# A change to a kernel

A Trainium2 kernel in raw Bass. Each change is traced through the code before it is run; then its result is given, and at the end why.

## The inputs

From the reference program:

~~~python
D_MODEL = 1024
BATCH = 1
SEQ = 256
DEPTH = 2
N_A_LAYERS = DEPTH // 2
N_B_LAYERS = DEPTH - N_A_LAYERS
EPS = 1e-6
NEG_INF = -1e30
ROPE_THETA = 10000.0
GLA_HEADS = 4
GLA_DK = D_MODEL // (2 * GLA_HEADS)
GLA_DV = D_MODEL // GLA_HEADS
GLA_GATE_RANK = 16
GLA_TAU = 16.0
GLA_CHUNK = 64
GLA_IN = 2 * GLA_HEADS * GLA_DK + 2 * GLA_HEADS * GLA_DV + GLA_GATE_RANK
NSA_HEADS = 16
NSA_KV_HEADS = 4
NSA_GROUP = NSA_HEADS // NSA_KV_HEADS
NSA_HEAD_DIM = D_MODEL // NSA_HEADS
CMP_BLOCK = 32
CMP_STRIDE = 16
CMP_HIDDEN = 4 * NSA_HEAD_DIM
SEL_BLOCK = 64
SEL_TOPK = 16
WINDOW = 512
NSA_QCHUNK = 32
NSA_IN = NSA_HEADS * NSA_HEAD_DIM + 3 * NSA_HEADS
NSA_KV_OUT = 6 * NSA_KV_HEADS * NSA_HEAD_DIM
FORCE_SCORE = 1e4
FFN_DIM = 2816
CONV_WIDTH = 3
gather_blocks = jax.vmap(jax.vmap(lambda blocks, ix: blocks[ix]))
DEPTH_2 = 1
CHUNK = 64
N_META = 16
D_MIX = D_MODEL
M_HEADS = 4
M_HEAD_DIM = (D_MIX // 2) // M_HEADS
M_WIDTH = M_HEADS * M_HEAD_DIM
CONV_W = 4
F_HEADS = 8
def setup_inputs(seed=0):
    out = dict(first_inputs(seed))
    for name, value in second_inputs(seed + 1).items():
        if name != "x":
            out[name + "_2"] = value
    return out
def setup_inputs(seed=0):
    import zlib
    import numpy as np
    out = dict(_drawn_inputs(seed))
    spreads = {}
    factors = {'gla_norm': 3.693,
     'kv_norm': 8.0,
     'cmp_pe_k': 8.0,
     'cmp_pe_v': 6.925,
     'norm_mix_2': 4.118,
     'b_igate_2': 64.0,
     'm_out_norm_2': 21.805,
     'f_q_norm_2': 8.0,
     'f_k_norm_2': 8.0,
     'norm_ffn_2': 22.996}
    for name, (base, spread) in spreads.items():
        noise = np.random.default_rng([zlib.crc32(name.encode()), seed]).standard_normal(out[name].shape)
        drawn = base * np.exp(spread * noise) if base else spread * noise
        out[name] = __import__('jax').numpy.asarray(drawn.astype(out[name].dtype))
    for name, factor in factors.items():
        out[name] = (out[name] * factor).astype(out[name].dtype)
    return out
~~~

## The kernel

This version passes the check below. Parts that the changes do not touch are left out, as marked.

~~~python
from contextlib import ExitStack
import numpy as np
import concourse.bass as bass
from concourse import mybir
F32 = mybir.dt.float32
F32R = mybir.dt.float32r
U32 = mybir.dt.uint32
ACT = mybir.ActivationFunctionType
ALU = mybir.AluOpType
AX = mybir.AxisListType
P = 128
D = 1024
KC = D // P
SEQ = 256
# ... lines 15 to 19 left out
GH, GDK, GDV, GC, GSUB = 4, 128, 256, 64, 16
# ... lines 21 to 25 left out
CB, CS = 32, 16
NCMP = (SEQ - CB) // CS + 1
CHID = 4 * ND
FF = 2816
FT = FF // P
# ... lines 31 to 33 left out
PH, PK, PQ = 8, 16, 128
NKEY = 128
RING = 6
HI = 3
def stream_plan():
    plan, at = {}, 0
    def add(name, count):
        nonlocal at
        plan[name] = (at, count)
        at += count
    add("gla_q", 4), add("gla_k", 4), add("gla_v", 8), add("gla_r", 8), add("gla_o", 8)
    add("ffn0", 3 * FT)
    add("nsa_raw", 4), add("nsa_rot_k", 4), add("nsa_q", 8), add("nsa_v", 4), add("cmp_k", 4), add("cmp_v", 4)
    add("nsa_o", 8)
    add("ffn1", 3 * FT)
# ... lines 49 to 55 stand in the diff
    for name, width in (
        ("g_mix0", KC), ("g_ffn0", KC), ("g_kv", KC), ("g_mix1", KC), ("g_ffn1", KC), ("g_mix2", KC), ("g_ffn2", KC),
        ("g_gla", KC), ("b_alpha", GH), ("conv0", 2 * FT * 4), ("conv1", 2 * FT * 4), ("conv_m", 2 * MH * MCONV),
        ("g_m", MH), ("g_fq", 1), ("g_fk", 1), ("b_forget", 1), ("b_input", 1), ("pe_k", CB // 2), ("pe_v", CB // 2),
        ("w2_k", 2 * P), ("w2_v", 2 * ND), ("w_alow", KC * GRANK), ("w_aup", GH * GDK), ("w_gates", KC * 3 * NH),
        ("w_gates2", KC * 36),
    ):
        plan[name] = (at, width)
# ... lines 64 to 66 left out
    plan, at = {}, 0
# ... lines 68 to 72 left out
        plan[name] = (at, width)
        at += width
    return plan, at
def constants():
    plan, width = const_plan()
# ... lines 78 to 85 left out
    turn = np.zeros((P, P))
# ... lines 87 to 106 left out
    put("iota", np.tile(np.arange(P, dtype=np.float32), (P, 1)))
    return c
def build(nc, stream, params, consts, keys, g_final, x_in, meta_in, out, stop=99):
    plan, n_tiles = stream_plan()
# ... lines 111 to 113 left out
    with ctx:
# ... lines 115 to 117 left out
        place = {"end": -(-slab_base // 32) * 32}
        def sb(name, shape, dt=F32):
            place[name] = place["end"]
            place["end"] += -(-4 * int(np.prod(shape[1:])) // 32) * 32
            assert place["end"] <= slab_base + slab_bytes, name
            return nc.alloc_sbuf_tensor_at(name, shape, dt, offset=place[name])
        def over(name, shape, host, at, dt=F32R):
            return nc.alloc_sbuf_tensor_at(name, shape, dt, offset=place[host] + 4 * at)
        def sem(name):
            return ctx.enter_context(nc.semaphore(name))
# ... lines 128 to 131 left out
        xn = sb("xn", [P, KC, L2])
        hT_hi, hT_lo = sb("hT_hi", [P, 2, SEQ], F32R), sb("hT_lo", [P, 2, SEQ], F32R)
        stat = sb("stat", [P, 64])
        arena = sb("arena", [P, NKEY * SEQ])
        ps = ctx.enter_context(nc.psum_tensor("ps", [P, 8, 512], F32))
# ... lines 137 to 142 left out
        def carve(start, *sizes):
            views = []
            for n in sizes:
                views.append(arena[:, start:start + n])
                start += n
            assert start <= NKEY * SEQ, start
            return views, start
        ident, iota = con("ident"), con("iota")
        (qT, kT, z, dec, bcum, qx, qb, ka, kd, kdT, vtok, rtok, att, state, ytok, yT), _ = carve(
            0, 1024, 1024, 1024, 1024, 1024, 1024, 1024, 4096, 1024, 1024, 2048, 2048, 512, 2048, 2048, 2048)
        (xs,), _ = carve(NKEY * SEQ - 3 * D, 3 * D)
        xs = xs.rearrange("p (t n) -> p t n", n=D)
        (cgate, cval, sgate, hfull), _ = carve(0, SEQ, SEQ, SEQ, SEQ)
        ring_lo = over("ring_lo", [P, RING, D], "ring", 0)
        ffn_hi = over("ffn_hi", [P, HI, D], "arena", 6144)
        ffn_w_hi = [ffn_hi[:, s, :] for s in range(HI)]
        ffn_x_hi = over("ffn_x_hi", [P, KC, SEQ], "arena", 9216)
        ffn_x_lo = over("ffn_x_lo", [P, KC, SEQ], "arena", 11264)
        (xkv, cmpraw, raw, rot, shifted, blk, hid, hidT, hvr, kcT, vcr, pc, pcT, vsw, gs, sc_a, sc_b, pt, csc), _ = carve(
            0, 2048, 1024, 3072, 3072, 2048, 1920, 512, 240, 1024, 64, 256, 1024, 1024, 1024, 96, 1024, 512, 1536, 512)
        oT = xkv
        (mqk, mo, fqk, fsq, v2, lin, wts, stm, sfx, bfx, ptf, y2T), _ = carve(
            0, 2176, 1088, 2176, 2176, 3072, 9 * L2, 2560, 2560, 1024, 448, 1280, 2048)
# ... lines 166 to 186 stand in the diff
        x_ready = sem("x_ready")
        sq_done, var_done, sd_done = sem("sq_done"), sem("var_done"), sem("sd_done")
        tok_ready = sem("tok_ready")
        t_done = sem("t_done")
        t_copied = sem("t_copied")
        small_done, fm_free = sem("small_done"), sem("fm_free")
        dve_step, act_step = sem("dve_step"), sem("act_step")
        act_rows = sem("act_rows")
        rot_done, rot_free = sem("rot_done"), sem("rot_free")
        hi_ok, lo_ok = sem("hi_ok"), sem("lo_ok")
        xhi_ok, xlo_ok = sem("xhi_ok"), sem("xlo_ok")
        cnt = {"dve": 0, "act": 0}
        def dlink(dve, ins):
            cnt["dve"] += 1
            ins.then_inc(dve_step, 1)
            dve.wait_ge(dve_step, cnt["dve"])
        def alink(act, ins):
            cnt["act"] += 1
            ins.then_inc(act_step, 1)
            act.wait_ge(act_step, cnt["act"])
        def v3(ap, n):
            return ap.rearrange("p (a n) -> p a n", n=n)
        def bcast(ap, *shape):
            return ap.broadcast_to([ap.shape[0], *shape])
# ... lines 211 to 237 left out
        def dve_norm(dve, name, gain=None):
            n = TILES[name]
            dve.wait_ge(sq_done, NBASE[name] + n)
            nc.vector.tensor_scalar(stat[:, 8:8 + n], stat[:, 0:n], 1.0 / D, EPS, ALU.mult, ALU.add).then_inc(var_done, 1)
# ... lines 242 to 250 left out
        def pe_transpose(pe, name, src, rows_of):
            first, n = TST[name]
            for i in range(n):
                pe.wait_ge(tok_ready, first + i + 1)
# ... lines 255 to 264 left out
        def dve_transpose(dve, name, cols_of, outs):
            first, n = TST[name]
# ... lines 267 to 277 left out
        def t_all(name):
            first, n = TST[name]
# ... lines 280 to 284 left out
        def w_wait(pe, n):
            pe.wait_ge(w_loaded[n % RING], 16 * (n // RING + 1))
# ... lines 287 to 292 left out
        def pe_column(pe, n, rhs, width):
            bank = fm_begin(pe)
# ... lines 295 to 299 left out
            last.then_inc(tile_done, 1)
# ... lines 301 to 304 left out
        def fm_wait(eng, k):
            kind, n = FM[k]
            eng.wait_ge(tile_done if kind == "tile" else small_done, n + 1)
# ... lines 308 to 312 left out
        def rows_wait(eng, name):
            first, n = plan[name]
            eng.wait_ge(tile_done, first + n)
        def pe_rows(pe, first, lhs, banks, n=KC):
            for k in range(n):
                w_wait(pe, first + k)
                for t, pair in enumerate(banks):
                    for half in range(2):
                        a = lhs(k, t)
                        last = nc.tensor.matmul(ps[0:a.shape[1], pair[half], :], a,
                                                ring[:, (first + k) % RING, half * 512:(half + 1) * 512],
                                                start=(k == 0), stop=(k == n - 1))
                last.then_inc(tile_done, 1)
            return last
        ROWB = [(2, 3), (4, 5)]
        def dve_residual(dve, name):
            rows_wait(dve, name)
            for t in range(TT):
                for half in range(2):
# ... lines 332 to 353 stand in the diff
            for c in range(KC):
                nc.tensor.matmul(ps[:, bank, 0:SEQ], w_hi[:, c, :], x_hi[:, c, :], start=(c == 0), stop=False)
                nc.tensor.matmul(ps[:, bank, 0:SEQ], w_hi[:, c, :], x_lo[:, c, :], start=False, stop=False)
                last = nc.tensor.matmul(ps[:, bank, 0:SEQ], w_lo[:, c, :], x_hi[:, c, :], start=False, stop=(c == KC - 1))
            last.then_inc(tile_done, 1)
        def split_rows(name, tile, buf, first, final):
            n = plan[name][0] + tile
            w_hi, w_lo = W_HI[name][tile % HI], ring_lo[:, n % RING, :]
            for t in range(TT):
                h_hi, h_lo = hT_hi[:, buf, t * P:(t + 1) * P], hT_lo[:, buf, t * P:(t + 1) * P]
                for a, w, st, sp_ in ((h_hi, w_hi, first, False), (h_hi, w_lo, False, False), (h_lo, w_hi, False, final)):
                    for half in range(2):
                        last = nc.tensor.matmul(ps[:, ROWB[t][half], :], a, w[:, half * 512:(half + 1) * 512],
                                                start=st, stop=sp_)
            last.then_inc(tile_done, 1)
        def split_hidden(dve, full, buf, step, done):
            nc.vector.tensor_copy(hT_hi[:, buf, :], full).then_inc(dve_step, 1)
            dve.wait_ge(dve_step, step)
            nc.vector.tensor_tensor(hT_lo[:, buf, :], full, hT_hi[:, buf, :].bitcast(F32), ALU.subtract).then_inc(done, 1)
        XCNT = {"ffn0": 1, "ffn1": 2, "ffn2": 3}
        def act_input(act, name, x_hi):
            act.wait_ge(t_copied, t_all(name))
            nc.scalar.activation(x_hi[:, :, :], xn[:, :, 0:SEQ], ACT.Copy).then_inc(xhi_ok, 1)
        def dve_input(dve, name, x_hi, x_lo):
            dve.wait_ge(xhi_ok, XCNT[name])
            nc.vector.tensor_tensor(x_lo[:, :, :], xn[:, :, 0:SEQ], x_hi[:, :, :].bitcast(F32), ALU.subtract).then_inc(xlo_ok, 1)
        abs_ok, ln_ok, dsub_ok, dexp_ok, dmul_ok = (sem(n) for n in ("abs_ok", "ln_ok", "dsub_ok", "dexp_ok", "dmul_ok"))
        att_done, att_ok, kdt_done, kdt_ok = (sem(n) for n in ("att_done", "att_ok", "kdt_done", "kdt_ok"))
        kv_done, state_ok, go_done, osq_ok, ovar_ok, osd_ok = (sem(n) for n in ("kv_done", "state_ok", "go_done", "osq_ok", "ovar_ok", "osd_ok"))
        c0_done, cg_done, cv_done, silu_done, h_ready = (sem(n) for n in ("c0_done", "cg_done", "cv_done", "silu_done", "h_ready"))
        shift_in, blk_ok, hid_ok, ht_done, ht_ok, kc_done, kc_ok, gate_done, gate_ok = (sem(n) for n in (
            "shift_in", "blk_ok", "hid_ok", "ht_done", "ht_ok", "kc_done", "kc_ok", "gate_done", "gate_ok"))
        cs_done, cs_ok, ce_ok, pc_ok, pct_done, pct_ok = (sem(n) for n in ("cs_done", "cs_ok", "ce_ok", "pc_ok", "pct_done", "pct_ok"))
        s_done, max_ok, exp_ok, p_ok, pt_done, pt_ok, pv_done, o_ok = (sem(n) for n in (
            "s_done", "max_ok", "exp_ok", "p_ok", "pt_done", "pt_ok", "pv_done", "o_ok"))
        mc0, msilu_ok, gab_ok, gln_ok, row_ok, col_done, col_ok = (sem(n) for n in (
            "mc0", "msilu_ok", "gab_ok", "gln_ok", "row_ok", "col_done", "col_ok"))
# ... lines 391 to 398 stand in the diff
        if stop != 99:
            last_tile = {1: plan["ffn0"][0], 2: plan["nsa_raw"][0], 3: plan["ffn1"][0], 4: plan["mix_q"][0],
                         5: plan["peer_q"][0], 6: n_tiles}[stop]
        block = ctx.enter_context(nc.Block())
        FM2 = GH * 3 + 1 + 4 + 12
        @block.sync
        def _(sp):
            for s in range(RING):
                sp.dma_start(ring[:, s, :], stream[s]).then_inc(w_loaded[s], 16)
            rounds = last_tile // RING
            with sp.Fori(1, rounds) as i:
                for s in range(RING):
                    sp.wait_ge(tile_done, i * RING + (s + 1 - RING))
                    sp.dma_start(ring[:, s, :], stream[i * RING + s]).then_inc(w_loaded[s], 16)
            for n in range(rounds * RING, last_tile):
                sp.wait_ge(tile_done, n + 1 - RING)
                sp.dma_start(ring[:, n % RING, :], stream[n]).then_inc(w_loaded[n % RING], 16)
# ... lines 416 to 425 left out
        def _(pe):
            def pe_ffn(layer):
                name, h0 = f"ffn{layer}", FT * layer
                def up(tile, bank, need, it=None):
                    split_wait(pe, name, tile, it)
                    if need is not None:
                        pe.wait_ge((cg_done, cv_done)[bank], need)
                    split_columns(name, tile, bank, ffn_x_hi, ffn_x_lo)
                def down(tile, f_par, first, last_f, need, it=None):
                    split_wait(pe, name, tile, it)
                    pe.wait_ge(h_ready, need)
                    split_rows(name, tile, f_par, first, last_f)
                def pair(tile, f, it=None):
                    for s in range(2):
                        need = None
                        if it is not None:
                            need = it * 2 + (h0 + f)
                        elif h0 + f:
                            need = h0 + f
                        up(tile + s, s, need, it)
                pe.wait_ge(xlo_ok, XCNT[name])
# ... lines 447 to 464 left out
            bank = fm_begin(pe)
# ... lines 466 to 472 left out
            for h in range(GH):
                bank = fm_begin(pe)
# ... lines 475 to 548 left out
                    nc.tensor.matmul(ps[:, 6 + (j - 1) % 2, 0:SEQ], con("turn"), rawv[:, j - 1, :],
                                     start=True, stop=True).then_inc(rot_done, 1)
# ... lines 551 to 672 left out
            bank = fm_begin(pe)
# ... lines 674 to 789 left out
            pe.wait_ge(t_copied, t_all("ffn2"))
            pe.wait_ge(keys_in, 16)
            qhTv = v3(qhT, SEQ)
            for j in range(2 * PH + 1):
                if j < 2 * PH:
                    pe_column(pe, plan["peer_q"][0] + j, xpT, SEQ)
                if j:
                    i = j - 1
                    pe.wait_ge(fm_free, fmc["pe"] - (1 if j < 2 * PH else 0))
                    if i % 4 == 0 and i >= 8:
                        pe.wait_ge(sc_ok, i // 4 - 1)
                    for t in range(TT):
                        last = nc.tensor.matmul(ps[:, 2 + 2 * (i // 4 % 2) + t, (i % 4) * P:(i % 4 + 1) * P],
# ... lines 803 to 808 stand in the diff
                for t in range(TT):
# ... lines 810 to 850 stand in the diff
            act.dma_start(prm[:, :], params).then_inc(prm_in, 16)
            act.dma_start(cst[:, :], consts).then_inc(prm_in, 16)
            act.wait_ge(dve_step, 1)
            def act_ffn(layer):
                cw = par(f"conv{layer}").rearrange("p (f s w) -> p f s w", s=2, w=4)
                n0, h0 = plan[f"ffn{layer}"][0], FT * layer
                name = f"ffn{layer}"
                def tile(f, k, need_u, need_h, need_c, it=None):
                    first = 3 * k - 1 if k else 0
                    for s, dst in enumerate((cgate, cval)):
                        act.wait_ge(tile_done, need_u + s)
                        if need_h is not None:
                            act.wait_ge((silu_done, h_ready)[s], need_h)
                        nc.scalar.activation(dst, ps[:, s, 0:SEQ], ACT.Identity, bias=cw[:, f, s, 3:4],
                                             scale=cw[:, f, s, 2:3]).then_inc(c0_done, 1)
# ... lines 866 to 869 left out
                    if 0 < k < FT - 1:
                        act.wait_ge(tile_done, need_u + 2)
# ... lines 872 to 879 left out
            def act_ahead(name):
                for tile in range(HI):
                    split_hi(act, name, tile)
# ... lines 883 to 886 left out
            rows_wait(act, "gla_v")
# ... lines 888 to 891 left out
            for buf, need in ((qx, 1), (ka, 2), (kd, 3)):
                act.wait_ge(dsub_ok, need)
                nc.scalar.activation(buf, buf, ACT.Exp, scale=1.0 / GTAU).then_inc(dexp_ok, 1)
            nc.scalar.activation(qb, bcum, ACT.Exp, scale=1.0 / GTAU).then_inc(dexp_ok, 1)
            rows_wait(act, "gla_r")
# ... lines 897 to 930 left out
            rows_wait(act, "nsa_v")
# ... lines 932 to 937 left out
            rows_wait(act, "cmp_v")
# ... lines 939 to 946 left out
            def copy_pt(u):
# ... lines 948 to 951 left out
                nc.scalar.activation(ptv[:, u % 2, 512:768], ps[:, 5, 0:256], ACT.Copy).then_inc(pt_ok, 1)
# ... lines 953 to 984 left out
            for j in range(2 * MH):
                fm_wait(act, FM2 + 1 + j)
                nc.scalar.activation(mqkv[:, j, :], ps[:, (FM2 + 1 + j) % 2, 0:L2], ACT.Copy,
                                     scale=cm[:, j, 3:4]).then_inc(mc0, 1)
# ... lines 989 to 992 left out
            rows_wait(act, "mix_v")
# ... lines 994 to 1016 left out
            for u in range(FH + 1):
# ... lines 1018 to 1025 left out
                if u:
# ... lines 1027 to 1030 left out
                    nc.scalar.activation(ptfv[:, w % 2, 0:256], ps[:, 4, 0:256], ACT.Copy)
                    nc.scalar.activation(ptfv[0:META, w % 2, 256:384], ps[0:META, 4, 256:384], ACT.Copy)
                    nc.scalar.activation(ptfv[:, w % 2, 384:512], ps[:, 5, 0:128], ACT.Copy)
                    nc.scalar.activation(ptfv[0:META, w % 2, 512:640], ps[0:META, 5, 128:256], ACT.Copy).then_inc(pt_ok, 1)
            if stop == 5:
                return
            act.wait_ge(x_ready, 12)
# ... lines 1038 to 1043 stand in the diff
                for t in range(TT):
# ... lines 1045 to 1077 stand in the diff
                cw = par(f"conv{layer}").rearrange("p (f s w) -> p f s w", s=2, w=4)
                u0, h0 = 2 * FT * layer, FT * layer
                name = f"ffn{layer}"
                def tile(f, k, c0, step, need_s, it=None):
                    first = 3 * k - 1 if k else 0
                    for s, dst in enumerate((cgate, cval)):
                        dve.wait_ge(c0_done, c0 + s)
                        nc.vector.scalar_tensor_tensor(dst[:, 1:SEQ], ps[:, s, 0:SEQ - 1], cw[:, f, s, 1:2], dst[:, 1:SEQ],
                                                       ALU.mult, ALU.add).then_inc(dve_step, 1)
                        dve.wait_ge(dve_step, step + (s + 1))
# ... lines 1088 to 1094 left out
                    nc.vector.tensor_tensor(hfull, sgate, cval, ALU.mult).then_inc(dve_step, 1)
                    dve.wait_ge(dve_step, step + 3)
# ... lines 1097 to 1102 left out
                d0 = cnt["dve"]
# ... lines 1104 to 1110 left out
            def dve_ahead(name):
                for tile in range(HI):
                    split_lo(dve, name, tile)
# ... lines 1114 to 1117 left out
            for h in range(2 * GH):
                bank = fm_take(dve)
                dst = v3(qT if h < GH else kT, SEQ)[:, h % GH, :]
                nc.vector.tensor_copy(dst, ps[:, bank, 0:SEQ]).then_inc(fm_free, 1)
            bank = fm_take(dve)
            nc.vector.tensor_copy(dec[0:GRANK, 0:SEQ], ps[0:GRANK, bank, 0:SEQ]).then_inc(fm_free, 1)
            for h in range(GH):
                bank = fm_take(dve)
# ... lines 1126 to 1141 left out
            nc.vector.tensor_tensor(qg[:, :, 1:NS, :], bs[:, :, 1:NS, :],
                                    bcast(bs[:, :, 0:NS - 1, GSUB - 1:GSUB], GR, NS - 1, GSUB), ALU.subtract).then_inc(dsub_ok, 1)
# ... lines 1144 to 1155 left out
            nc.vector.tensor_tensor(kav, kav, bcast(kT.unsqueeze(1), NS, GH * SEQ), ALU.mult).then_inc(dmul_ok, 1)
# ... lines 1157 to 1207 left out
            for j in range(4):
                bank = fm_take(dve)
# ... lines 1210 to 1214 left out
            for j in range(13):
                if j < 12:
                    bank = fm_take(dve)
# ... lines 1218 to 1227 left out
            for b, pe_ in ((0, "pe_k"), (1, "pe_v")):
                for g in range(NKV):
                    src = shv[:, b, g, :].rearrange("p (n l e) -> p l n e", l=CB // 4, e=2)
                    lo, hi = src[:, :, 0:NCMP, 0], src[:, :, 1:NCMP + 1, 0]
# ... lines 1232 to 1326 left out
            bank = fm_take(dve)
# ... lines 1328 to 1334 left out
            for j in range(2 * MH):
                bank = fm_take(dve)
# ... lines 1337 to 1353 left out
            for j in range(12):
                bank = fm_take(dve)
                dst = v3(mo, L2)[:, j, :] if j < 4 else v3(fqk, L2)[:, j - 4, :]
# ... lines 1357 to 1416 left out
            def flogits(u):
# ... lines 1418 to 1427 left out
                nc.vector.tensor_reduce(stat[:, 33 + c:34 + c], a[:, L2:416], AX.X, ALU.max, negate=True).then_inc(max_ok, 1)
# ... lines 1429 to 1446 left out
            dve_norm(dve, "ffn2")
            dve_transpose(dve, "ffn2", own_cols, [(xpT, "g_ffn2")])
            dve_input(dve, "ffn2", peer_x_hi, peer_x_lo)
            for j in range(2 * PH):
                bank = fm_take(dve)
                nc.vector.tensor_copy(v3(qhT, SEQ)[:, j, :], ps[:, bank, 0:SEQ]).then_inc(fm_free, 1)
            scv = scs.rearrange("p (l n) -> p l n", n=NKEY)
# ... lines 1454 to 1472 stand in the diff
            for l in range(NT):
# ... lines 1474 to 1545 stand in the diff
                    last = nc.vector.tensor_tensor(part, ps[:, ROWB[t][half], :], part, ALU.add)
                last.then_inc(fin_ok, 1)
def column_tiles(w, dst):
    k, n = w.shape
    dst[...] = w.reshape(k // P, P, n // P, P).transpose(2, 1, 0, 3).reshape(n // P, P, -1)
def pack_stream(a):
    plan, total = stream_plan()
    out = np.empty((total, P, D), np.float32)
    def part(name):
        at, n = plan[name]
        return out[at:at + n]
# ... lines 1557 to 1562 left out
    for layer in range(2):
        dst = part(f"ffn{layer}")
# ... lines 1565 to 1567 left out
        dst[0], dst[1] = cols[0], cols[FT]
# ... lines 1569 to 1579 left out
    for name, key in (("cmp_k", "cmp_k_w1"), ("cmp_v", "cmp_v_w1")):
        part(name)[...] = a[key].reshape(4, 4, P, CHID).transpose(0, 2, 1, 3).reshape(4, P, D)
    w = a["w_in_2"][0]
    column_tiles(w[:, 0:512], part("mix_q"))
    column_tiles(w[:, 512:1024], part("mix_k"))
    column_tiles(w[:, 1536:2048], part("mix_og"))
    column_tiles(w[:, 2056:2568], part("mix_fq"))
    column_tiles(w[:, 2568:3080], part("mix_fk"))
    part("mix_v")[:, :, 0:512] = w[:, 1024:1536].reshape(KC, P, 512)
# ... lines 1589 to 1599 stand in the diff
    out = np.zeros((P, width), np.float32)
    def put(name, v, row=0):
        at, w = plan[name]
        v = v.reshape(v.shape[0], -1)
        out[row:row + v.shape[0], at:at + v.shape[1]] = v
    def rows(v):
        return v.reshape(-1, P).T
# ... lines 1607 to 1654 left out
~~~

## The check

Each version is built for the chip and then run in the instruction-level simulator with its race detector on. The run must end, and the outputs must be finite and agree with the reference within bounds. A version can fail by a data race, a semaphore race, a deadlock, NaN or inf, wrong values, a read of memory that it has not written, or a refusal by the build. The simulator fills memory that was never written with NaN and refuses most reads of bytes that still belong to an earlier tile.

## Change 1, to the kernel above

~~~diff
--- before.py
+++ after.py
@@ -49,7 +49,7 @@
     add("mix_q", 4), add("mix_k", 4), add("mix_og", 4), add("mix_fq", 4), add("mix_fk", 4), add("mix_v", 8)
     add("mix_o", 8)
     add("peer_q", 2 * PH)
-    add("peer", 2 * NKEY)
+    add("peer_u", NKEY), add("peer_v", NKEY)
     return plan, at
 def param_plan():
     plan, at = {}, 0
@@ -166,21 +166,23 @@
         (em, dn, hn), _ = carve(4 * 2176 - 1088 + 3072 + 9 * L2, 1024, 1024, 1024)
         (gfin, xm), _ = carve(NKEY * SEQ - 5 * D, D, D)
         xm = xm[0:META, :]
-        gates_j = arena[:, :].rearrange("p (j t) -> p j t", t=SEQ)
+        acts = arena[:, :].rearrange("p (j t) -> p j t", t=SEQ)
         route = sb("route", [P, 3, SEQ])
         onehot = sb("onehot", [P, 2, 2, 4, P])
-        (qhT, scs, tv, ti, cand, tops, topi, pa, pb, ix, eq, tmp2, keysT), _ = carve(
-            0, 4096, 4096, 512, 512, 512, 256, 256, 256, 256, 1024, 4096, 512, 2048)
+        (qhT, keysT, scs, tv, ti, cand, tops, topi, pa, pb, ix, tmp2, eq), _ = carve(
+            NKEY * SEQ - 18432, 4096, 2048, 4096, 512, 512, 512, 256, 256, 256, 256, 1024, 512, 4096)
         keysT = keysT.rearrange("p (i n) -> p i n", n=NKEY)
-        gbuf = sb("gbuf", [P, 2, SEQ])
         tmp = sb("tmp", [P, SEQ])
         colb = sb("colb", [P, 48])
         xpT = xn
         peer_x_hi = over("peer_x_hi", [P, KC, SEQ], "prm", 0)
         peer_x_lo = over("peer_x_lo", [P, KC, SEQ], "cst", P)
         assert pwidth >= KC * SEQ and P + KC * SEQ <= cplan["iota"][0]
-        peer_hi_a, peer_hi_b = over("peer_hi_a", [P, 2, D], "xn", 0), over("peer_hi_b", [P, D], "onehot", 0)
-        peer_w_hi = [peer_hi_a[:, 0, :], peer_hi_a[:, 1, :], peer_hi_b[:, :]]
+        peer_hi_a, peer_hi_u = over("peer_hi_a", [P, 2, D], "xn", 0), over("peer_hi_u", [P, D], "hT_hi", 0)
+        peer_hi_v = over("peer_hi_v", [P, D], "onehot", 0)
+        assert place["hT_lo"] == place["hT_hi"] + 8 * SEQ
+        u_w_hi = [peer_hi_u[:, :], peer_hi_a[:, 0, :], peer_hi_a[:, 1, :]]
+        v_w_hi = [peer_hi_a[:, 1, :], peer_hi_a[:, 0, :], peer_hi_v[:, :]]
         w_loaded = [sem(f"w_loaded{s}") for s in range(RING)]
         tile_done = sem("tile_done")
         prm_in, x_in_sem, meta_sem, fin_sem, keys_in = (sem(n) for n in ("prm_in", "x_in", "meta_in", "gfin_in", "keys_in"))
@@ -332,22 +334,24 @@
                     part = x[:, t, half * 512:(half + 1) * 512]
                     last = nc.vector.tensor_tensor(part, ps[:, ROWB[t][half], :], part, ALU.add)
                 last.then_inc(x_ready, 1)
-        SPLIT0 = {"ffn0": 0, "ffn1": 3 * FT, "peer": 6 * FT}
-        W_HI = {"ffn0": ffn_w_hi, "ffn1": ffn_w_hi, "peer": peer_w_hi}
-        def split_hi(act, name, tile, it=None, turns=1):
+        SPLIT0 = {"ffn0": 0, "ffn1": 3 * FT, "peer_u": 6 * FT, "peer_v": 6 * FT + NKEY}
+        W_HI = {"ffn0": ffn_w_hi, "ffn1": ffn_w_hi, "peer_u": u_w_hi, "peer_v": v_w_hi}
+        UMID = 78
+        assert UMID % RING == 0 and UMID * SEQ <= NKEY * SEQ - 18432 + 4096 + 2048
+        def split_hi(act, name, tile, it=None):
             n = plan[name][0] + tile
             turn = 16 * (n // RING + 1)
-            act.wait_ge(w_loaded[n % RING], turn if it is None else it * (16 * turns) + turn)
+            act.wait_ge(w_loaded[n % RING], turn if it is None else it * 16 + turn)
             nc.scalar.activation(W_HI[name][tile % HI], ring[:, n % RING, :], ACT.Copy).then_inc(hi_ok, 1)
-        def split_lo(dve, name, tile, it=None, turns=1):
+        def split_lo(dve, name, tile, it=None):
             n = plan[name][0] + tile
             need = SPLIT0[name] + tile + 1
-            dve.wait_ge(hi_ok, need if it is None else it * (RING * turns) + need)
+            dve.wait_ge(hi_ok, need if it is None else it * RING + need)
             nc.vector.tensor_tensor(ring_lo[:, n % RING, :], ring[:, n % RING, :], W_HI[name][tile % HI].bitcast(F32),
                                     ALU.subtract).then_inc(lo_ok, 1)
-        def split_wait(pe, name, tile, it=None, turns=1):
+        def split_wait(pe, name, tile, it=None):
             need = SPLIT0[name] + tile + 1
-            pe.wait_ge(lo_ok, need if it is None else it * (RING * turns) + need)
+            pe.wait_ge(lo_ok, need if it is None else it * RING + need)
         def split_columns(name, tile, bank, x_hi, x_lo):
             n = plan[name][0] + tile
             w_hi, w_lo = v3(W_HI[name][tile % HI], P), v3(ring_lo[:, n % RING, :], P)
@@ -391,8 +395,8 @@
         fsq_ok, fss_done, fvar_ok, fsd_ok, fn_ok = (sem(n) for n in ("fsq_ok", "fss_done", "fvar_ok", "fsd_ok", "fn_ok"))
         ms_done, mw_ok, mexp_ok, mst_ok, mnum_done, mb_done, em_ok, hn_ok, hsq_ok, hss_done, hvar_ok, hsd_ok, y2_ok = (sem(n) for n in (
             "ms_done", "mw_ok", "mexp_ok", "mst_ok", "mnum_done", "mb_done", "em_ok", "hn_ok", "hsq_ok", "hss_done", "hvar_ok", "hsd_ok", "y2_ok"))
-        qh_ok, sc_done, sc_ok, gsub_ok, gexp_ok, rt_ok, rt_done, route_ok, oh_ok, oh_used, g_done, g_ok = (sem(n) for n in (
-            "qh_ok", "sc_done", "sc_ok", "gsub_ok", "gexp_ok", "rt_ok", "rt_done", "route_ok", "oh_ok", "oh_used", "g_done", "g_ok"))
+        qh_ok, sc_done, sc_ok, gsub_ok, gexp_ok, rt_ok, rt_done, route_ok, oh_ok, eq_ok, g_done, g_ok = (sem(n) for n in (
+            "qh_ok", "sc_done", "sc_ok", "gsub_ok", "gexp_ok", "rt_ok", "rt_done", "route_ok", "oh_ok", "eq_ok", "g_done", "g_ok"))
         gelu_ok, ph_ok, fin_ok, out_sem = (sem(n) for n in ("gelu_ok", "ph_ok", "fin_ok", "out_sem"))
         print("sems left", len(nc.free_semaphores), "sbuf", nc.sbuf_bytes_remaining) if stop != 99 else None
         last_tile = n_tiles
@@ -803,6 +807,18 @@
                                                 qhTv[:, i, t * P:(t + 1) * P], keysT[:, i, :], start=True, stop=True)
                     if i % 4 == 3:
                         last.then_inc(sc_done, 1)
+            u0 = plan["peer_u"][0]
+            def expert_u(tile, it=None):
+                split_wait(pe, "peer_u", tile, it)
+                if tile >= 2:
+                    pe.wait_ge(gelu_ok, tile - 1 if it is None else it * RING + (tile - 1))
+                split_columns("peer_u", tile, tile % 2, peer_x_hi, peer_x_lo)
+            pe.wait_ge(xlo_ok, XCNT["ffn2"])
+            for tile in range(RING):
+                expert_u(tile)
+            with pe.Fori(0, UMID // RING - 1) as i:
+                for k in range(RING):
+                    expert_u(RING + k, i)
             ixv = ix.rearrange("p (a t n) -> p a t n", a=4, t=TT)
             pe.wait_ge(rt_ok, 1)
             for a in range(3):
@@ -810,41 +826,36 @@
                     last = nc.tensor.transpose(ps[:, 6 + a // 2, (a % 2) * SEQ + t * P:(a % 2) * SEQ + (t + 1) * P],
                                                ixv[:, a, t, :], ident)
             last.then_inc(rt_done, 1)
+            rest = (NKEY - UMID) // RING
+            with pe.Fori(0, rest) as i:
+                for k in range(RING):
+                    expert_u(UMID + k, i)
+            for tile in range(UMID + rest * RING, NKEY):
+                expert_u(tile)
+            def token_gates(g, b):
+                pe.wait_ge(oh_ok, g + 1)
+                for q in range(4):
+                    last = nc.tensor.matmul(ps[:, 6 + b, q * P:(q + 1) * P], onehot[:, b, 0, q, :],
+                                            onehot[:, b, 1, q, :], start=True, stop=True)
+                last.then_inc(g_done, 1)
             pe.wait_ge(route_ok, 1)
-            with pe.Fori(0, SEQ // 8) as i:
+            for b in range(2):
+                token_gates(b, b)
+            with pe.Fori(1, SEQ // 8) as i:
                 for b in range(2):
-                    pe.wait_ge(oh_ok, i * 2 + (b + 1))
-                    pe.wait_ge(g_ok, i * 2 + (b + 1))
-                    for q in range(4):
-                        last = nc.tensor.matmul(ps[:, 6 + b, q * P:(q + 1) * P], onehot[:, b, 0, q, :],
-                                                onehot[:, b, 1, q, :], start=True, stop=True)
-                    last.then_inc(g_done, 1)
-            def expert_u(tile, bank, need, it=None):
-                split_wait(pe, "peer", tile, it, 2)
-                if need is not None:
-                    pe.wait_ge(gelu_ok, need)
-                split_columns("peer", tile, bank, peer_x_hi, peer_x_lo)
-            def expert_v(tile, buf, first, last_j, need, it=None):
-                split_wait(pe, "peer", tile, it, 2)
-                pe.wait_ge(ph_ok, need)
-                split_rows("peer", tile, buf, first, last_j)
-            def step(j):
-                expert_u(2 * j - 1, j % 2, j - 1 if j >= 2 else None)
-                expert_v(2 * j, (j - 1) % 2, j == 1, False, j)
-            pe.wait_ge(xlo_ok, XCNT["ffn2"])
-            expert_u(0, 0, None)
-            for j in range(1, 4):
-                step(j)
-            LOOPS = (NKEY - 4) // 6
-            with pe.Fori(0, LOOPS) as i:
-                for k in range(6):
-                    j = 4 + k
-                    need_u, need_v = i * 6 + (j - 1), i * 6 + j
-                    expert_u(2 * j - 1, j % 2, need_u, i)
-                    expert_v(2 * j, (j - 1) % 2, False, False, need_v, i)
-            for j in range(4 + 6 * LOOPS, NKEY):
-                step(j)
-            expert_v(2 * NKEY - 1, 1, False, True, NKEY)
+                    pe.wait_ge(g_ok, i * 2 + (b - 1))
+                    token_gates(i * 2 + b, b)
+            def expert_v(tile, it=None):
+                split_wait(pe, "peer_v", tile, it)
+                pe.wait_ge(ph_ok, tile + 1 if it is None else it * RING + (tile + 1))
+                split_rows("peer_v", tile, tile % 2, tile == 0, tile == NKEY - 1)
+            for tile in range(2):
+                expert_v(tile)
+            with pe.Fori(0, (NKEY - 2) // RING - 1) as i:
+                for k in range(RING):
+                    expert_v(2 + k, i)
+            for tile in range(NKEY - RING, NKEY):
+                expert_v(tile)
         @block.scalar
         def _(act):
             act.dma_start(x[:, :, :], x_in.rearrange("(t p) d -> p t d", p=P)).then_inc(x_in_sem, 16)
@@ -1038,6 +1049,7 @@
             act.dma_start(keysT, keys).then_inc(keys_in, 16)
             act_norm(act, "ffn2")
             act_input(act, "ffn2", peer_x_hi)
+            split_hi(act, "peer_u", 0)
             scv = scs.rearrange("p (t i n) -> p t i n", t=TT, i=2 * PH)
             for i in range(4):
                 act.wait_ge(sc_done, i + 1)
@@ -1045,33 +1057,50 @@
                     last = nc.scalar.activation(scv[:, t, 4 * i:4 * i + 4, :],
                                                 ps[:, 2 + 2 * (i % 2) + t, :].rearrange("p (i n) -> p i n", n=NKEY), ACT.Copy)
                 last.then_inc(sc_ok, 1)
+            for tile in range(1, HI):
+                split_hi(act, "peer_u", tile)
+            u0, v0 = plan["peer_u"][0], plan["peer_v"][0]
+            def gelu(j, tile, it=None):
+                need = u0 + tile + 1
+                act.wait_ge(tile_done, need if it is None else it * RING + need)
+                nc.scalar.activation(acts[:, j, :], ps[:, tile % 2, 0:SEQ], ACT.Gelu).then_inc(gelu_ok, 1)
+                if tile + HI < NKEY:
+                    split_hi(act, "peer_u", tile + HI, it)
+            GEXP = 8 * RING
+            with act.Fori(0, GEXP // RING) as i:
+                for k in range(RING):
+                    gelu(i * RING + k, k, i)
             act.wait_ge(gsub_ok, 1)
             nc.scalar.activation(tops, tops, ACT.Exp).then_inc(gexp_ok, 1)
+            with act.Fori(0, (UMID - GEXP) // RING) as i:
+                for k in range(RING):
+                    gelu(i * RING + (GEXP + k), GEXP + k, i)
             act.wait_ge(route_ok, 1)
-            act.sem_inc(g_ok, 2)
+            rest = (NKEY - HI - UMID) // RING
+            with act.Fori(0, rest) as i:
+                for k in range(RING):
+                    gelu(i * RING + (UMID + k), UMID + k, i)
+            for tile in range(UMID + rest * RING, NKEY):
+                gelu(tile, tile)
+            for tile in range(2):
+                split_hi(act, "peer_v", tile)
             with act.Fori(0, SEQ // 8) as i:
                 for b in range(2):
-                    act.wait_ge(g_done, i * 2 + (b + 1))
-                    nc.scalar.activation(gates_j[:, :, bass.ds(i * 8 + 4 * b, 4)],
-                                         ps[:, 6 + b, :].rearrange("p (t j) -> p j t", j=NKEY), ACT.Copy).then_inc(g_ok, 1)
+                    act.wait_ge(eq_ok, i * 2 + (b + 1))
+                    for q in range(4):
+                        last = nc.scalar.activation(onehot[:, b, 1, q, :], onehot[:, b, 1, q, :], ACT.Copy,
+                                                    scale=route[:, 2, bass.ds(i * 8 + (4 * b + q), 1)])
+                    last.then_inc(oh_ok, 1)
             act.wait_ge(g_done, SEQ // 4)
-            act_ahead("peer")
-            def gelu(par_, need_a, need_h):
-                act.wait_ge(tile_done, need_a)
-                if need_h is not None:
-                    act.wait_ge(ph_ok, need_h)
-                nc.scalar.activation(gbuf[:, par_, :], ps[:, par_, 0:SEQ], ACT.Gelu).then_inc(gelu_ok, 1)
-            n0 = plan["peer"][0]
-            gelu(0, n0 + 1, None)
-            split_hi(act, "peer", HI)
-            with act.Fori(0, (NKEY - 2) // 6) as i:
-                for j in range(1, 7):
-                    gelu(j % 2, i * 12 + (n0 + 2 * j), i * 6 + (j - 1))
-                    split_hi(act, "peer", 2 * j - 1 + HI, i, 2)
-                    act.wait_ge(tile_done, i * 12 + (n0 + 2 * j + 1))
-                    split_hi(act, "peer", 2 * j + HI, i, 2)
-            j = NKEY - 1
-            gelu(j % 2, n0 + 2 * j, j - 1)
+            split_hi(act, "peer_v", 2)
+            rest = (NKEY - HI) // RING
+            with act.Fori(0, rest) as i:
+                for k in range(RING):
+                    act.wait_ge(tile_done, i * RING + (v0 + k + 1))
+                    split_hi(act, "peer_v", k + HI, i)
+            for tile in range(rest * RING, NKEY - HI):
+                act.wait_ge(tile_done, v0 + tile + 1)
+                split_hi(act, "peer_v", tile + HI)
         @block.vector
         def _(dve):
             def dve_ffn(layer):
@@ -1454,19 +1483,39 @@
             NL = TT * 2 * PH
             tvv, tiv = v3(tv, PK), v3(ti.bitcast(U32), PK)
             dve.wait_ge(sc_ok, 4)
-            def top16(lists, src, vals, idxs):
+            UPRE = UMID + HI
+            lo_at = {"n": HI}
+            for tile in range(HI):
+                split_lo(dve, "peer_u", tile)
+            def next_lo():
+                if lo_at["n"] < UPRE:
+                    split_lo(dve, "peer_u", lo_at["n"])
+                    lo_at["n"] += 1
+            def top16(lists, src, vals, idxs, every):
                 for part in range(2):
                     for l in range(lists):
                         last = nc.vector.max(vals[:, l, 8 * part:8 * part + 8], src[:, l, :])
-                    dlink(dve, last)
+                        if l % every == every - 1 or l == lists - 1:
+                            last.then_inc(dve_step, 1)
+                            cnt["dve"] += 1
+                            next_lo()
+                    dve.wait_ge(dve_step, cnt["dve"])
                     for l in range(lists):
                         last = nc.vector.max_index(idxs[:, l, 8 * part:8 * part + 8], vals[:, l, 8 * part:8 * part + 8], src[:, l, :])
-                    dlink(dve, last)
+                        if l % every == every - 1 or l == lists - 1:
+                            last.then_inc(dve_step, 1)
+                            cnt["dve"] += 1
+                            next_lo()
+                    dve.wait_ge(dve_step, cnt["dve"])
                     if part == 0:
                         for l in range(lists):
                             last = nc.vector.match_replace(src[:, l, :], vals[:, l, 0:8], src[:, l, :], -3.0e38)
-                        dlink(dve, last)
-            top16(NL, scv, tvv, tiv)
+                            if l % every == every - 1 or l == lists - 1:
+                                last.then_inc(dve_step, 1)
+                                cnt["dve"] += 1
+                                next_lo()
+                        dve.wait_ge(dve_step, cnt["dve"])
+            top16(NL, scv, tvv, tiv, 8)
             NT = TT * PH
             pairs = tv.rearrange("p (l h k) -> p l h k", h=2, k=PK)
             candv = v3(eq, PK * PK)
@@ -1474,72 +1523,103 @@
                 last = nc.vector.tensor_tensor(candv[:, l, :].rearrange("p (a b) -> p a b", b=PK),
                                                bcast(pairs[:, l, 0, :].unsqueeze(2), PK, PK),
                                                bcast(pairs[:, l, 1, :].unsqueeze(1), PK, PK), ALU.add)
-            dlink(dve, last)
+                if l % 4 == 3:
+                    last.then_inc(dve_step, 1)
+                    cnt["dve"] += 1
+                    next_lo()
+            dve.wait_ge(dve_step, cnt["dve"])
             topv, topiv = v3(tops, PK), v3(topi.bitcast(U32), PK)
-            top16(NT, candv, topv, topiv)
+            top16(NT, candv, topv, topiv, 4)
             dlink(dve, nc.vector.tensor_copy(tmp[:, 32:32 + NT], topv[:, :, 0]))
             nc.vector.tensor_tensor(topv, topv, bcast(tmp[:, 32:32 + NT].unsqueeze(2), NT, PK), ALU.subtract).then_inc(gsub_ok, 1)
+            next_lo()
             pau, pbu = pa.bitcast(U32), pb.bitcast(U32)
             nc.vector.tensor_scalar(pau, topi.bitcast(U32), 4, None, ALU.logical_shift_right)
             dlink(dve, nc.vector.tensor_scalar(pbu, topi.bitcast(U32), 15, None, ALU.bitwise_and))
             ixf = ix.rearrange("p (a n) -> p a n", a=4)
-            ident_i = v3(cand, PK)
             nc.vector.tensor_copy(cand, ti.bitcast(U32))
             nc.vector.tensor_copy(tmp2[:, 0:256], pau)
             dlink(dve, nc.vector.tensor_copy(tmp2[:, 256:512], pbu))
+            next_lo()
             kf = cand.rearrange("p (l h k) -> p l h k", h=2, k=PK)
             eqv = eq.rearrange("p (l k c) -> p l k c", k=PK, c=PK)
-            io = bcast(iota[:, 0:PK].unsqueeze(1).unsqueeze(1), NT, PK, PK)
+            QL = NT // 4
+            io = bcast(iota[:, 0:PK].unsqueeze(1).unsqueeze(1), QL, PK, PK)
             for a in range(2):
                 place = tmp2[:, 256 * a:256 * (a + 1)].rearrange("p (l k) -> p l k", k=PK)
-                dlink(dve, nc.vector.tensor_tensor(eqv, bcast(place.unsqueeze(3), NT, PK, PK), io, ALU.is_equal))
-                dlink(dve, nc.vector.tensor_tensor(eqv, eqv, bcast(kf[:, :, a, :].unsqueeze(2), NT, PK, PK), ALU.mult))
-                dlink(dve, nc.vector.tensor_reduce(ixf[:, a, :], eqv, AX.X, ALU.add))
+                for l in range(0, NT, QL):
+                    e = eqv[:, l:l + QL]
+                    dlink(dve, nc.vector.tensor_tensor(e, bcast(place[:, l:l + QL].unsqueeze(3), QL, PK, PK), io, ALU.is_equal))
+                    dlink(dve, nc.vector.tensor_tensor(e, e, bcast(kf[:, l:l + QL, a, :].unsqueeze(2), QL, PK, PK), ALU.mult))
+                    next_lo()
+                    dlink(dve, nc.vector.tensor_reduce(ixf[:, a, l * PK:(l + QL) * PK], e, AX.X, ALU.add))
+                    next_lo()
             dve.wait_ge(gexp_ok, 1)
             dlink(dve, nc.vector.tensor_reduce(tmp[:, 0:NT], topv, AX.X, ALU.add))
             dlink(dve, nc.vector.reciprocal(tmp[:, 16:16 + NT], tmp[:, 0:NT]))
             nc.vector.tensor_tensor(ixf[:, 2, :].rearrange("p (l k) -> p l k", k=PK), topv,
                                     bcast(tmp[:, 16:16 + NT].unsqueeze(2), NT, PK), ALU.mult).then_inc(rt_ok, 1)
+            print("lo in routing", lo_at["n"], "of", UPRE)
+            with_loop = (UPRE - lo_at["n"]) // RING
+            if with_loop:
+                first = lo_at["n"]
+                with dve.Fori(0, with_loop) as i:
+                    for k in range(RING):
+                        split_lo(dve, "peer_u", first + k, i)
+                lo_at["n"] += with_loop * RING
+            while lo_at["n"] < UPRE:
+                next_lo()
             dve.wait_ge(rt_done, 1)
             nc.vector.tensor_copy(route[:, 0:2, :], v3(ps[:, 6, :], SEQ))
             nc.vector.tensor_copy(route[:, 2, :], ps[:, 7, 0:SEQ]).then_inc(route_ok, 1)
-            dve.wait_ge(route_ok, 1)
-            d0 = cnt["dve"]
-            def onehots(b, t, need, step):
+            rest = (NKEY - UPRE) // RING
+            with dve.Fori(0, rest) as i:
+                for k in range(RING):
+                    split_lo(dve, "peer_u", UPRE + k, i)
+            for tile in range(UPRE + rest * RING, NKEY):
+                split_lo(dve, "peer_u", tile)
+            def onehots(b, t, need):
                 if need is not None:
                     dve.wait_ge(g_done, need)
-                nc.vector.tensor_tensor(onehot[:, b, 0], bcast(iota.unsqueeze(1), 4, P),
-                                        bcast(route[:, 0, bass.ds(t, 4)].unsqueeze(2), 4, P), ALU.is_equal)
-                nc.vector.tensor_tensor(onehot[:, b, 1], bcast(iota.unsqueeze(1), 4, P),
-                                        bcast(route[:, 1, bass.ds(t, 4)].unsqueeze(2), 4, P), ALU.is_equal).then_inc(dve_step, 1)
-                dve.wait_ge(dve_step, step)
-                nc.vector.tensor_tensor(onehot[:, b, 1], onehot[:, b, 1],
-                                        bcast(route[:, 2, bass.ds(t, 4)].unsqueeze(2), 4, P), ALU.mult).then_inc(oh_ok, 1)
+                for a in range(2):
+                    last = nc.vector.tensor_tensor(onehot[:, b, a], bcast(iota.unsqueeze(1), 4, P),
+                                                   bcast(route[:, a, bass.ds(t, 4)].unsqueeze(2), 4, P), ALU.is_equal)
+                last.then_inc(eq_ok, 1)
+            def gated(b, t, need):
+                a = acts[:, :, bass.ds(t, 4)]
+                dve.wait_ge(g_done, need)
+                nc.vector.tensor_tensor(a, a, ps[:, 6 + b, :].rearrange("p (t j) -> p j t", j=NKEY), ALU.mult).then_inc(g_ok, 1)
+            dve.wait_ge(route_ok, 1)
             for b in range(2):
-                onehots(b, 4 * b, None, d0 + b + 1)
-            with dve.Fori(1, SEQ // 8) as i:
+                onehots(b, 4 * b, None)
+            for tile in range(2):
+                split_lo(dve, "peer_v", tile)
+            dve.wait_ge(gelu_ok, NKEY)
+            with dve.Fori(0, SEQ // 8 - 1) as i:
                 for b in range(2):
-                    onehots(b, i * 8 + 4 * b, i * 2 + (b - 1), i * 2 + (d0 + b + 1))
-            cnt["dve"] = d0 + SEQ // 4
-            def gated(par_, j, need, step):
-                g = gbuf[:, par_, :]
-                dve.wait_ge(gelu_ok, need)
-                nc.vector.tensor_tensor(g, g, gates_j[:, j, :], ALU.mult).then_inc(dve_step, 1)
-                dve.wait_ge(dve_step, step + 1)
-                split_hidden(dve, g, par_, step + 2, ph_ok)
-            dve_ahead("peer")
-            dve.wait_ge(g_ok, 2 + SEQ // 4)
-            d0 = cnt["dve"]
-            gated(0, 0, 1, d0)
-            split_lo(dve, "peer", HI)
-            with dve.Fori(0, (NKEY - 2) // 6) as i:
-                for j in range(1, 7):
-                    gated(j % 2, i * 6 + j, i * 6 + (j + 1), i * 12 + (d0 + 2 * j))
-                    for tile in (2 * j - 1 + HI, 2 * j + HI):
-                        split_lo(dve, "peer", tile, i, 2)
-            j = NKEY - 1
-            gated(j % 2, j, j + 1, d0 + 2 * j)
-            rows_wait(dve, "peer")
+                    onehots(b, i * 8 + (4 * b + 8), i * 2 + (b + 1))
+                    gated(b, i * 8 + 4 * b, i * 2 + (b + 1))
+            for b in range(2):
+                g = SEQ // 4 - 2 + b
+                gated(b, 4 * g, g + 1)
+            dve.wait_ge(g_ok, SEQ // 4)
+            v0, d0 = plan["peer_v"][0], cnt["dve"]
+            for j in range(2):
+                split_hidden(dve, acts[:, j, :], j, d0 + j + 1, ph_ok)
+            split_lo(dve, "peer_v", 2)
+            def behind(tile, j, done, step, it=None):
+                dve.wait_ge(tile_done, done)
+                split_hidden(dve, acts[:, j, :], tile % 2, step, ph_ok)
+                if tile + HI < NKEY:
+                    split_lo(dve, "peer_v", tile + HI, it)
+            rest = (NKEY - HI) // RING
+            with dve.Fori(0, rest) as i:
+                for k in range(RING):
+                    behind(k, i * RING + (k + 2), i * RING + (v0 + k + 1), i * RING + (d0 + 3 + k), i)
+            for tile in range(rest * RING, NKEY - 2):
+                behind(tile, tile + 2, v0 + tile + 1, d0 + 3 + tile)
+            cnt["dve"] = d0 + NKEY
+            rows_wait(dve, "peer_v")
             for t in range(TT):
                 for half in range(2):
                     part = x[:, t, half * 512:(half + 1) * 512]
@@ -1589,11 +1669,9 @@
     part("mix_v")[:, :, 512:1024] = w[:, 3080:3592].reshape(KC, P, 512)
     part("mix_o")[...] = a["w_out_2"][0].reshape(KC, P, D)
     column_tiles(a["peer_query_2"][0], part("peer_q"))
-    dst = part("peer")
-    u = a["peer_u_2"][0].reshape(NKEY, NKEY, KC, P).transpose(1, 3, 2, 0).reshape(NKEY, P, D)
-    v = a["peer_v_2"][0].reshape(NKEY, NKEY, D).transpose(1, 0, 2)
-    dst[0], dst[1::2][:NKEY - 1] = u[0], u[1:]
-    dst[2::2], dst[2 * NKEY - 1] = v[:NKEY - 1], v[NKEY - 1]
+    u = a["peer_u_2"][0].reshape(NKEY, NKEY, KC, P).transpose(1, 3, 2, 0)
+    part("peer_u")[...] = u.reshape(NKEY, P, D)
+    part("peer_v")[...] = a["peer_v_2"][0].reshape(NKEY, NKEY, D).transpose(1, 0, 2)
     return out
 def pack_params(a):
     plan, width = param_plan()
~~~

### Trace

1. Hunks in order, no judgement.
 - `stream_plan`: "peer" (256 interleaved tiles) becomes "peer_u" 128, then "peer_v" 128, right after `peer_q` 16.
 - Buffers: `acts` covers the whole arena; the routing carve moves to 14336; `gbuf` goes; `u_w_hi` uses `hT_hi`/`hT_lo` and `xn`; `v_w_hi` uses `xn` and `onehot`.
 - `split_hi/lo/wait`: `turns` dropped, two SPLIT0 bases.
 - Semaphores: `oh_used` becomes `eq_ok`.
 - PE: expert_u tiles on banks 0/1, transposes and token gates on 6/7, expert_v on 2 to 5.
 - ACT: `split_hi(act, "peer_u", 0)` before the score evacuations, then gelu into `acts`, onehot scaling, v splits.
 - DVE: `next_lo` inside routing, gating of `acts` in place, hidden splits.
 - `pack_stream`: u then v.

2. Stream bases. gla 4+4+8+8+8=32; ffn0 66 gives 98; nsa 28 gives 126; nsa_o 8 gives 134; ffn1 66 gives 200; mix 28 gives 228; mix_o 8 gives 236. So `peer_q` is 236..251, `peer_u` 252..379, `peer_v` 380..507, total 508. The packing fills the same order, u tile j being `u[j]` and v tile j the j-th row block.

3. Routing carve: 4096+2048+4096+512·3+256·4+1024+512+4096=18432, so it ends at 32768 exactly. `UMID*SEQ`=19968 against 14336+6144=20480 holds: the first 78 activations touch only `qhT` and `keysT`. Their readers, the score matmuls, are closed by ACT's `act.wait_ge(sc_done, i + 1)` through 4, ahead of any gelu.

4. Does overlaying `peer_hi_u` on `hT_hi` fit? 2·256 plus 2·256 floats is 1024=D, with the placement assert. The first write is `split_hi(act, "peer_u", 0)` after `act.wait_ge(x_ready, 12)`, well behind ffn1. No overlap fault there.

5. The new ACT instruction has neighbours. Program order on ACT is `act_norm`, `act_input`, `split_hi(act, "peer_u", 0)`, then `act.wait_ge(sc_done, i + 1)` with `last.then_inc(sc_ok, 1)`. ACT is strict FIFO by the Trainium skill's PSUM page, so the score copies stand behind the split's wait. What does that wait need? n=252, slot 0, `turn`=16·(42+1)=688, which is the 43rd load of slot 0, meaning tile 252 itself.

6. Who loads tile 252? In the sync loop i=42, s=0: `sp.wait_ge(tile_done, i * RING + (s + 1 - RING))` = 252-5 = 247. That needs tiles 0..246 finished, and tile 246 is `peer_q` column j=10.

7. Can PE reach column 10 without ACT's score copies? PE loop by hand:
 - j=0: column 236, no score. j=1: column 237, score i=0. Up to j=8: column 244, score i=7; `sc_done` reaches 1 at i=3 and 2 at i=7.
 - j=9: `pe_column(pe, plan["peer_q"][0] + j, ...)` runs tile 245, making `tile_done` 246. Then i=8: `if i % 4 == 0 and i >= 8: pe.wait_ge(sc_ok, i // 4 - 1)`, which is `sc_ok` ≥ 1.
 - j=10, tile 246, comes after that wait in the PE stream.
 The TensorE reorder window named in the skill only pulls weight loads ahead of matmuls; matmuls stay in program order, so column 10 cannot pass the wait.

8. Is there another source for any link? `sc_ok` is incremented only by ACT's score copy, behind the stuck split. `tile_done` rises once per stream tile, which the gelu wait `u0 + tile + 1` also takes for granted, so 246 is exact at that point. `w_loaded[0]` gains 16 per slot-0 load and holds 16·42=672, short of 688. The initial fill and `Fori` are the only loads printed. The cycle is: ACT waits for load 252, SP waits for `tile_done` 247, PE waits for `sc_ok` 1, ACT would give `sc_ok` 1. It closes on every schedule, since no timing enters. In the version before, the first peer split followed the score copies, so the cycle was absent.

9. Remaining places, briefly. DVE before `gsub_ok`: `lo_at` starts at 3; `top16(NL, ..., 8)` adds 5 passes of 4 = 20, giving 23; the candidates add 4, giving 27; `top16(NT, ..., 4)` adds 20, giving 47. The last split there is tile 46, and ACT before `gsub_ok` has split up to 47+3=50. So no second cycle sits there. After it come 2 and 16 more, giving 65 of 81; two loop trips give 77, and 77..80 follow singly. ACT supplies hi up to 77+3=80 before its `route_ok` wait. That balances.

10. Counts by `it`: six tiles per trip advance each slot's `w_loaded` by 16 and `hi_ok`/`lo_ok` by 6; 6 is divisible by 3 and 2, so the hi slot and bank stay static. ACT's third gelu loop covers 78..119 and the static tail 120..127. V splits: `rest`=20, tiles 3..122, tail 120..124 splitting 123..127. PE v: 2 + 20·6 = 122, then 122..127. These agree.

11. Token gates: bank 6+b is rewritten for group 2i+b after `g_ok` ≥ 2i+b-1, which is the gating of group 2i+b-2. For i=1, b=0 that is 1, group 0. `v` tile 2 overwrites `onehot` only after `g_done` 64. The first hidden split, which reuses `hT`, follows `dve.wait_ge(gelu_ok, NKEY)`, hence u tile 127. The load of `gfin`, which shares bytes with `acts`, sits in left-out lines and is not judged.

12. Weighing. The one fault found is certain and early: the early split of peer_u tile 0 asks for a load that is released one `peer_q` column later than PE can get without `sc_ok`. It is met before any of the new expert code runs, so nothing later matters for the first failure. The forecast is a deadlock among ACT, SP and PE, with `tile_done` standing at 246.

Verdict before the run: it deadlocks (chance of passing: 4 in 100).

### Result

The version deadlocked.

~~~text
DeadlockException: Deadlock detected!
simulate(): machine quiescent with 30 timeline(s) still parked — deadlock:
  core 0 I-2894: parked on SemWait { wait: SyncWait { sync_type: semaphore, id: 200, ant_name: Some("sc_ok"), wait_mode: sem_ge_imm, wait_value: Some(1), wait_reg: None }, receive_overhead_ns: 29 }
  core 0 I-4507: parked on SemWait { wait: SyncWait { sync_type: semaphore, id: 100, ant_name: Some("w_loaded0"), wait_mode: sem_ge_imm, wait_value: Some(688), wait_reg: None }, receive_overhead_ns: 8 }
[cut]
~~~

## Trying a fix

Steps 5 to 8 found this fault. In the message, I-2894 is PE parked on `sc_ok` 1 and I-4507 is ACT parked on `w_loaded0` 688; the rest is cut. A repair must place the tile 0 split behind the score copies.

~~~diff
--- before.py
+++ after.py
@@ -1050,5 +1050,4 @@
             act_norm(act, "ffn2")
             act_input(act, "ffn2", peer_x_hi)
-            split_hi(act, "peer_u", 0)
             scv = scs.rearrange("p (t i n) -> p t i n", t=TT, i=2 * PH)
             for i in range(4):
@@ -1058,5 +1057,5 @@
                                                 ps[:, 2 + 2 * (i % 2) + t, :].rearrange("p (i n) -> p i n", n=NKEY), ACT.Copy)
                 last.then_inc(sc_ok, 1)
-            for tile in range(1, HI):
+            for tile in range(HI):
                 split_hi(act, "peer_u", tile)
             u0, v0 = plan["peer_u"][0], plan["peer_v"][0]
~~~

The score copies now need only `sc_done`, so PE passes both `sc_ok` waits and SP loads tile 252. ACT still makes three early splits in tile order, so the `hi_ok` counts hold. DVE splits tiles 0 to 46 before `gsub_ok` and tile 47 after it, which lets `gelu` 47 finish. The new loops' counts and buffer reuses balance. The main risk is a hidden race or the left-out load of `gfin`, which shares bytes with `acts`. Chance of passing: 80 in 100.

The patched version passed the check.

The run confirms that the patch cures the cycle and that the rest of the change passes the simulator; the patched version was not run on a chip. "A repair must place the tile 0 split behind the score copies" asks too much: the first copy gives `sc_ok` 1, which frees column 10. The patch gives up the split of tile 0 ahead of the last three copies. No other printed place needs mending.

## Why change 1 failed

The deciding rule, that a queue's later instructions wait behind its blocked one, comes from the Trainium skill's PSUM page: ScalarE is strict FIFO, and matmuls keep program order. A chip would hang too, as no timing enters (not run); the skill's debugging page lists unsatisfiable semaphore waits as a cause. In the kernel before the change, `act_ahead("peer")` followed the score copies.

The trace in hindsight. Steps 5 to 8 decided it. Recounted, one side remark is false: step 8 calls the initial fill and `Fori` the only loads printed, but the tail loop `for n in range(rounds * RING, last_tile):` is printed too, and its tile 504 loads slot 0. It runs after the `Fori`, so the 672 and the cycle stand. Step 2's "j-th row block" is loose: after `transpose(1, 0, 2)`, v tile j holds rows j, j + 128 and so on. Step 9's counts 23, 27, 47, 65 and 77, step 10's loop bounds and step 3's 18432 all hold. The trace named no second fault. The pass of the patched version supports steps 9 to 11 in the simulator, including that no second cycle sits in routing. The `gfin` load that step 11 left unjudged lies in left-out lines, and the pass raises no objection to it.

To carry over. When a change moves a wait for a streamed tile earlier on an in-order engine, compute which tile completion releases that load. Then check that nothing which that completion needs, directly or through other engines, stands behind the moved wait.
